# A change to a kernel

A Trainium2 kernel in Tile. Each change is traced through the code before it is run; then its result is given, and at the end why.

## The inputs

From the reference program:

~~~python
D_MODEL = 1024
BATCH = 1
SEQ = 1024
DEPTH = 2
GRID_W = 64
CTX_LEN = 256
EPS = 1e-6
N_MOD = 6
A_HEADS = 8
A_KV_HEADS = 2
A_GROUP = A_HEADS // A_KV_HEADS
A_HEAD_DIM = 64
A_WIDTH = A_HEADS * A_HEAD_DIM
A_KV_WIDTH = A_KV_HEADS * A_HEAD_DIM
A_SCALE = A_HEAD_DIM ** -0.5
ROPE_THETA = 10000.0
ROPE_FREQS = A_HEAD_DIM // 4
Q_BLOCK = 128
B_GROUPS = 4
B_WIDTH = D_MODEL // 2
B_GROUP_DIM = B_WIDTH // B_GROUPS
POOL_WINDOWS = (2, 4, 8, 16)
EVEN_IN = A_WIDTH + 2 * A_KV_WIDTH + B_WIDTH
EVEN_OUT = A_WIDTH + B_WIDTH
C_HEADS = 16
C_HEAD_DIM = D_MODEL // C_HEADS
C_WIDTH = C_HEADS * C_HEAD_DIM
C_SCALE = C_HEAD_DIM ** -0.5
NA_ROWS_MAX = 8
NA_COLS = 16
N_GROUPS = 4
E_PER_GROUP = 8
N_EXPERTS = N_GROUPS * E_PER_GROUP
TOP_K = 2
D_EXPERT = D_MODEL // 2
MOE_BLOCK = 128
kernel_name = 'hybrid_gqa_pool_natten_hmoe_diffusion'
_drawn_inputs = setup_inputs
def setup_inputs(seed: int = 0) -> dict:
    key = jax.random.key(seed)
    ks = iter(jax.random.split(key, 32))
    n_even = (DEPTH + 1) // 2
    n_odd = DEPTH // 2
    D = D_MODEL
    def nrm(shape, scale):
        return jax.random.normal(next(ks), shape, jnp.float32) * scale
    return {
        'x': nrm((BATCH, SEQ, D), 1.0),
        'c': nrm((BATCH, D), 1.0),
        'ctx': nrm((BATCH, CTX_LEN, D), 1.0),
        'c_ctx': nrm((D,), 1.0),
        'ada_w': nrm((DEPTH, D, N_MOD * D), 0.5 * D ** -0.5),
        'ada_b': nrm((DEPTH, N_MOD * D), 0.02),
        'norm_mix_g': 1.0 + nrm((DEPTH, D), 0.1),
        'norm_ffn_g': 1.0 + nrm((DEPTH, D), 0.1),
        'even_w_in': nrm((n_even, D, EVEN_IN), D ** -0.5),
        'even_w_out': nrm((n_even, EVEN_OUT, D), EVEN_OUT ** -0.5),
        'a_q_gain': 1.0 + nrm((n_even, A_HEAD_DIM), 0.1),
        'a_k_gain': 1.0 + nrm((n_even, A_HEAD_DIM), 0.1),
        'pool_w': nrm((n_even, B_GROUPS, B_GROUP_DIM, B_GROUP_DIM), B_GROUP_DIM ** -0.5),
        'pool_scale': 1.0 + nrm((n_even, B_WIDTH), 0.1),
        'odd_w_in': nrm((n_odd, D, 3 * C_WIDTH), D ** -0.5),
        'odd_w_out': nrm((n_odd, C_WIDTH, D), C_WIDTH ** -0.5),
        'na_rel_bias': nrm((n_odd, C_HEADS, 2 * NA_ROWS_MAX - 1, 2 * NA_COLS - 1), 0.5),
        'moe_w_group': nrm((DEPTH, D, N_GROUPS), D ** -0.5),
        'moe_b_group': nrm((DEPTH, N_GROUPS), 0.01),
        'moe_w_expert': nrm((DEPTH, D, N_EXPERTS), D ** -0.5),
        'moe_b_expert': nrm((DEPTH, N_EXPERTS), 0.01),
        'moe_w1': nrm((DEPTH, N_EXPERTS, D, D_EXPERT), D ** -0.5),
        'moe_w3': nrm((DEPTH, N_EXPERTS, D, D_EXPERT), D ** -0.5),
        'moe_w2': nrm((DEPTH, N_EXPERTS, D_EXPERT, D), D_EXPERT ** -0.5),
        'final_g': 1.0 + nrm((D,), 0.1),
    }
def setup_inputs(seed=0):
    import zlib
    import numpy as np
    out = dict(_drawn_inputs(seed))
    spreads = {}
    factors = {'a_q_gain': 8.0,
     'a_k_gain': 8.0,
     'na_rel_bias': 4.161,
     'moe_b_group': 19.508,
     'moe_b_expert': 7.968}
    for name, (base, spread) in spreads.items():
        noise = np.random.default_rng([zlib.crc32(name.encode()), seed]).standard_normal(out[name].shape)
        drawn = base * np.exp(spread * noise) if base else spread * noise
        out[name] = jnp.asarray(drawn.astype(out[name].dtype))
    for name, factor in factors.items():
        out[name] = (out[name] * factor).astype(out[name].dtype)
    return out
~~~

## The kernel

This version passes the check below. Parts that the changes do not touch are left out, as marked.

~~~python
from contextlib import ExitStack
import numpy as np
import concourse.bacc as bacc
import concourse.bass as bass
import concourse.tile as tile
from concourse import bass_utils, mybir
F32 = mybir.dt.float32
F32R = mybir.dt.float32r
BF = mybir.dt.bfloat16
I32 = mybir.dt.int32
AF = mybir.ActivationFunctionType
ALU = mybir.AluOpType
# ... lines 13 to 15 left out
P = 128
D = 1024
KD = D // P
S = 1024
LC = 256
NT_LAT = S // P
NT_CTX = LC // P
NT = NT_LAT + NT_CTX
# ... lines 24 to 28 left out
NE = 32
# ... lines 30 to 32 left out
NIF = 5
# ... lines 34 to 37 left out
NCOL = NE + NOVER
# ... lines 39 to 42 left out
class Route:
    def __init__(self, net, l, tiles, es):
        self.net, self.nc, self.tiles, self.n, self.l, self.es = net, net.nc, tiles, len(tiles), l, es
# ... lines 46 to 68 left out
    def choose(self, i):
# ... lines 70 to 72 left out
        T = lambda shape, name, d=F32: self.p2.tile([P] + shape, d, name=name)
# ... lines 74 to 113 left out
    def rank(self, i):
# ... lines 115 to 121 left out
        R = self.p2.tile([P, 2, P], BF, name="R1")
        for c in range(2):
            v.tensor_scalar(R[:, c], self.iota128, self.rk[:, i, c:c + 1], None, op0=ALU.is_equal)
        self.late[i] = self.late[i], R
    def place(self, i):
        rh, R = self.late.pop(i)
        for c in range(2):
            self.nc.tensor.matmul(self.tb, R[:, c], rh[:, c], start=i == 0 and c == 0, stop=i == self.n - 1 and c == 1)
    def rows(self, tb, c0, n):
# ... lines 131 to 140 left out
        v.tensor_copy(net.pidx[:, c0:c0 + n], tv)
# ... lines 142 to 144 left out
    def extra(self):
# ... lines 146 to 148 left out
        T = lambda shape, name, d=F32: p.tile([P] + shape, d, name=name)
# ... lines 150 to 181 left out
        R = T([n2, P], "R", BF)
        v.tensor_tensor(R, bc(self.iota128[:, None, :], [n2, P]), bc(rm[:, :, None], [n2, P]), op=ALU.is_equal)
# ... lines 184 to 192 left out
        for i in range(n2):
            nc.tensor.matmul(tb, R[:, i], rh[:, :, i], start=i == 0, stop=i == n2 - 1)
# ... lines 195 to 202 left out
    def runs(self):
        out = []
        for i, t in enumerate(self.tiles):
# ... lines 206 to 208 left out
            else:
                out.append((i, (t, 1)))
        return out
class Net:
# ... lines 213 to 232 left out
    def pool(self, name, bufs, space=None, side=None):
        kw = {"space": space} if space is not None else {}
        if side is not None:
            kw["side"] = side
# ... lines 237 to 239 left out
    def load_raw(self, src, pool=None):
        r = (pool or self.raw).tile([P, 2048], F32, name="raw")[:, :src.shape[1]]
        self.nc.sync.dma_start(r, src)
# ... lines 243 to 255 left out
    def split(self, hi, lo, src, rest=None):
        self.nc.scalar.activation(hi, src, AF.Copy)
        (rest or self.nc.vector).tensor_tensor(lo, src, fr(hi), op=ALU.subtract)
# ... lines 259 to 266 left out
    def ada_chunk(self, l, j):
        nc, ps = self.nc, self.aps
        acc = ps.tile([P, 512], F32, name="ada_acc", tag=self.atag)
        for kk in range(2):
            raw = self.load_raw(self.A["ada_w"][l, j, kk]).rearrange("p (k f) -> p k f", f=512)
            for k in range(4):
                cs = slice(32 * k, 32 * k + 32)
# ... lines 274 to 289 left out
    def l0_proj(self):
# ... lines 291 to 294 left out
        with ExitStack() as es:
# ... lines 296 to 307 left out
            for k in range(KD):
                r = self.load_raw(A["even_w_in"][k * P:(k + 1) * P, :])
                h = w1.tile([P, 1280], F32R, name=f"wh{k}")
                lo = w1.tile([P, 1280], F32R, name=f"wl{k}")
                self.split(h, lo, r)
                wh.append(h)
                wl.append(lo)
# ... lines 315 to 323 left out
            def turn(t, x):
                side = 0 if t < NT_LAT else 1
                hh = hp.tile([P, KD, P], F32R, name="hh")
                hl = hp.tile([P, KD, P], F32R, name="hl")
                for g in range(2):
# ... lines 329 to 333 left out
                    for i in range(4):
                        k = g * 4 + i
                        nc.vector.tensor_scalar(f[:, i], tp[:, i], self.amp[:, 0, 0, k, side:side + 1],
                                                self.modT[0][:, k, side:side + 1], op0=ALU.mult, op1=ALU.add)
                    self.split(hh[:, g * 4:g * 4 + 4], hl[:, g * 4:g * 4 + 4], f)
                return hh, hl
            def product(hh, hl):
                outs = []
                for nm, w0, w1_ in (("q", 0, 512), ("kv", 512, 768), ("u", 768, 1280)):
                    o = ps.tile([P, w1_ - w0], F32, name=nm + "_ps")
                    n = 0
                    for k in range(KD):
                        for a, b in ((hh, wh[k]), (hl, wh[k]), (hh, wl[k])):
                            nc.tensor.matmul(o, a[:, k], b[:, w0:w1_], start=n == 0, stop=n == 23)
                            n += 1
                    outs.append(o)
# ... lines 350 to 371 left out
    def l0_heads(self, t, q, kv, p1, p2, sm):
# ... lines 373 to 391 left out
        if lat:
# ... lines 393 to 395 left out
            src = qf.rearrange("p h (a b f) -> p h a b f", a=2, b=2)
            for hs, he, ti in ((0, 8, 2), (8, 10, 3)):
                tb = tabs[:, ti].rearrange("p (a b f) -> p a b f", a=2, b=2)
                for b in range(2):
                    nc.vector.tensor_tensor(sn[:, hs:he, :, b, :], src[:, hs:he, :, 1 - b, :],
# ... lines 401 to 442 left out
    def l0_pool(self, p1, psp):
# ... lines 444 to 456 left out
        inner = slice(U0, UW - 8)
        for g in range(4):
# ... lines 459 to 479 left out
            parts = (U0, 512, pair[:, 0]), (U0 + 512, 512, pair[:, 1]), (U1, LC, small)
            for c0, n, hi_lo in parts:
# ... lines 482 to 484 left out
            for c0, n, hi_lo in parts:
# ... lines 486 to 504 left out
    def side_rows(self, l, side, pool, psp):
        m = self.modT[l]
        return (self.row(pool, psp, m[:, 16:24, side], "row_g1"),
                self.row(pool, psp, self.amp[:, l, 1, :, side], "row_a2"),
                self.row(pool, psp, m[:, 24:32, side], "row_s2"))
    def resident(self, pool, w, name):
        hi, lo = [], []
        for k in range(KD):
# ... lines 513 to 517 left out
            hi.append(h)
            lo.append(lw)
        return hi, lo
    def out_tile(self, l, t, lhs, wh, wl, x, rows, p2, sm, ops):
# ... lines 522 to 524 left out
        for hf in range(2):
            cs = slice(hf * 512, (hf + 1) * 512)
            o = ops.tile([P, 512], F32, name="op", tag="op")
            n = 0
            last = 3 * len(lhs) - 1
            for k, (ah, al) in enumerate(lhs):
                for a, b in ((ah, wh[k]), (al, wh[k]), (ah, wl[k])):
                    nc.tensor.matmul(o, a, b[:, cs], start=n == 0, stop=n == last)
# ... lines 533 to 556 left out
    def l0_attn(self):
        nc, tc, A = self.nc, self.tc, self.A
        with ExitStack() as es:
# ... lines 560 to 577 left out
            def scores(u, g):
# ... lines 579 to 584 left out
                for a in range(c0, NT * P, 512):
                    b = min(a + 512, NT * P)
                    for hl in range(2):
                        nc.tensor.matmul(sp[:, a - c0:b - c0], u["qt"][:, h, :], KT[:, u["kv"], hl, a:b], start=hl == 0, stop=hl == 1)
# ... lines 589 to 595 left out
            def expo(u, g, p, nm):
                nk = u["nk"]
                nc.scalar.activation(p[:, :nk], p[:, :nk], AF.Exp, bias=nm, scale=-1.0, accum_out=u["sums"][:, g:g + 1])
                u["ps"].append(p)
            def turn(u, n, maxed=None):
                kt = u["kts"][n]
                tp = psp.tile([P, 4, P], F32, name="p_tp", tag="tp")
                cs = slice(kt * P - u["c0"], kt * P - u["c0"] + P)
# ... lines 604 to 608 left out
                if maxed is not None:
                    maxed.append(least(*maxed.pop()))
# ... lines 611 to 624 left out
            def close2(u):
# ... lines 626 to 628 left out
                for e in range(2):
                    me = slice(64 * e, 64 * e + 64)
                    nc.vector.tensor_tensor(u["oth"][me], u["acc"][me, e::2, :], u["oth"][me], op=ALU.add)
            def close3(u):
                t, kv = u["t"], u["kv"]
                rbs = p2.tile([P, 2, P], F32, name="rbs")
                for e in range(2):
                    me = slice(64 * e, 64 * e + 64)
# ... lines 637 to 639 left out
            for t in order:
                lat = t < NT_LAT
                c0 = 0 if lat else S
                for kv in range(AKV):
                    units.append({"t": t, "kv": kv, "c0": c0, "nk": NT * P - c0, "kts": order if lat else [8, 9], "ps": [],
# ... lines 645 to 647 left out
            for v, u in zip(units, units[1:]):
                m = len(v["kts"])
                for g in range(4):
                    due.setdefault(max(at + min(AT[g] * m // 10, m - 4 - 2), -4), []).append((u, g))
                at += m
            late = {}
            for i in range(-4, len(steps) + 4):
# ... lines 655 to 658 left out
                elif got is None:
                    got = []
                    for k, (u, g) in enumerate(due[i]):
                        x = scores(u, g)
                        if k < len(due[i]) - 1:
                            expo(*least(*x))
                        else:
                            got = [x]
                for f in late.pop(i, []):
                    f()
                if i + 4 < len(steps):
                    turn(*steps[i + 4], got or None)
                elif got:
                    got = [least(*got[0])]
                if i >= 0 and got:
                    late.setdefault(i + 1, []).append(lambda x=got[0]: expo(*x))
                if 0 <= i < len(steps):
                    u, n = steps[i]
                    values(u, n)
                    if n == len(u["kts"]) - 1:
                        for d, f in ((1, close1), (2, close2), (3, close3)):
                            late.setdefault(i + d, []).append(lambda f=f, u=u: f(u))
                    if u["t"] < NT_LAT:
                        next(mixer, None)
            for _ in mixer:
                pass
    def mix_out(self, l, halves, w_out, xsrc, tiles, route):
        nc, tc, A = self.nc, self.tc, self.A
        with ExitStack() as es:
            pl = lambda name, bufs, **k: es.enter_context(self.pool(f"{name}{l}", bufs, **k))
            p1 = pl("pe_1", 1)
            p2 = pl("pe_2", 2)
            sm = pl("pe_s", 2)
            psp = pl("pe_tp", 2, space=PSUM)
            ops = pl("pe_op", 4, space=PSUM)
            if l == 0:
                self.atag = "op"
                self.ae = pl("ada_e", 1)
                self.aps = ops
            wr = p1.tile([P, KD, P], F32, name="wr")
            with tc.issue_after(self.after):
                nc.sync.dma_start(wr, A["wr"][l].rearrange("(k p) f -> p k f", p=P))
                wh, wl = self.resident(p1, w_out, "wo")
            h2s = []
            n = len(tiles)
            for i in range(n + 3):
                if i < n:
                    t = tiles[i]
                    if t in (8, 0):
                        rows = self.side_rows(l, 0 if t < NT_LAT else 1, p1, psp)
                    x = p2.tile([P, D], F32, name="x")
                    nc.sync.dma_start(x, xsrc(t))
                    lhs = []
                    for j, half in enumerate(halves):
                        src = half(t)
                        w = src.shape[1]
                        ah = p2.tile([P, w, P], F32R, name=f"ah{j}")
                        al = p2.tile([P, w, P], F32R, name=f"al{j}")
                        self.split(ah, al, src)
                        lhs += [(ah[:, k], al[:, k]) for k in range(w)]
                    h2s.append(self.out_tile(l, t, lhs, wh, wl, x, rows, p2, sm, ops))
                if l == 0 and 1 <= i <= 4:
                    self.ada_chunk(*self.ada_todo.pop(0))
                if 1 <= i < n + 1:
                    self.logits(l, tiles[i - 1], h2s[i - 1], p1, psp, ops, wr)
                    route.choose(i - 1)
                if 2 <= i < n + 2:
                    route.rank(i - 2)
                if 3 <= i:
                    route.place(i - 3)
    def route_setup(self):
        c = self.const
        self.wts = c.tile([P, NT, 2], F32, name="wts")
        self.pidx = c.tile([P, NCOL], I32, name="pidx")
        self.tidx = c.tile([P, NCOL], I32, name="tidx")
        self.elist = c.tile([1, NOVER], I32, name="elist")
        self.nover = c.tile([1, 1], I32, name="nover")
    def moe(self, l, route, rt):
        nc, tc, A = self.nc, self.tc, self.A
        self.y_d = self.dram.tile([2 * NT * P, D], F32, name=f"y_d{l}")
        with ExitStack() as es:
            pl = lambda name, bufs, **k: es.enter_context(self.pool(f"{name}{l}", bufs, **k))
            R = "right"
            hl = pl("mo_hl", 6, side=R)
            px = pl("mo_x", 1, side=R)
            tps = pl("mo_tp", 3, space=PSUM, side=R)
            hps = pl("mo_h", 1, space=PSUM, side=R)
            xg = []
            for i in range(2):
                g = px.tile([P, D], F32, name=f"xg{i}")
                nc.gpsimd.memset(g, 0.0)
                xg.append(g)
            xs = [[px.tile([P, KD, P], F32R, name=f"x{n}{i}") for n in "hl"] for i in range(2)]
            hbs = [px.tile([P, DE], F32, name=f"hb{i}") for i in range(2)]
            more = pl("mo_raw", 2, side=R)
            turns = [-1]
            def piece(src, early=False):
                turns[0] += 1
                r = self.load_raw(src, more if turns[0] % 6 >= 4 else None)
                h = hl.tile([P, 2048], F32R, name="m_hi")
                lo = hl.tile([P, 2048], F32R, name="m_lo")
                for c in range(0, 2048, 1024):
                    cs = slice(c, c + 1024)
                    nc.scalar.activation(h[:, cs], r[:, cs], AF.Copy)
                    (nc.gpsimd if early else nc.vector).tensor_tensor(lo[:, cs], r[:, cs], fr(h[:, cs]), op=ALU.subtract)
                return h, lo
            class Weights:
                def __init__(self, src):
                    self.src, self.have = src, {}
                def __call__(self, nm, pc, early=False):
# ... lines 769 to 776 stand in the diff
                e = nc.values_load(self.elist[0:1, at], engines=(mybir.EngineType.SP,), min_val=0, max_val=NE - 1)
                return Weights(lambda w, pc: w[l, bass.ds(e, 1), pc].rearrange("a p f -> (a p) f"))
            def gather(x, gi):
                nc.gpsimd.indirect_dma_start(out=x, out_offset=None, in_=self.h2_d[:, :],
                                             in_offset=bass.IndirectOffsetOnAxis(ap=gi, axis=0),
                                             bounds_check=NT * P - 1, oob_is_err=False)
            def turn(n, x=None):
                x = xg[n % NXG] if x is None else x
                xh, xl = xs[n % 2]
                for g in range(2):
                    tp = tps.tile([P, 4, P], F32, name="x_tp", tag="tp")
                    for j in range(4):
                        k = g * 4 + j
                        nc.tensor.transpose(tp[:, j, :], x[:, k * P:(k + 1) * P], self.ident)
                    self.split(xh[:, g * 4:g * 4 + 4], xl[:, g * 4:g * 4 + 4], tp)
            def fetch(n):
                gather(xg[n % NXG], self.tidx[:, n:n + 1])
            def hidden(nm):
                return hps.tile([P, DE], F32, name="h_" + nm, bufs=2 if nm == "w1" else 1)
            def up(o, w, nm, pc, i):
                xh, xl = xs[i]
                wh, wl = w(nm, pc)
                for kk in range(4):
                    k = pc * 4 + kk
                    cs = slice(kk * DE, (kk + 1) * DE)
                    for n, (a, b) in enumerate(((xh, wh), (xl, wh), (xh, wl))):
                        nc.tensor.matmul(o, a[:, k, :], b[:, cs], start=k == 0 and n == 0, stop=k == 7 and n == 2)
            def gate(o1):
                sl = px.tile([P, DE], F32, name="sl", bufs=2)
                nc.scalar.activation(sl, o1, AF.Silu)
                return sl
            def mid(o3, sl, i):
                nc.vector.tensor_tensor(hbs[i], o3, sl, op=ALU.mult)
            def turn_mid(i):
                tp = tps.tile([P, 4, P], F32, name="b_tp", tag="tp")
                for j in range(4):
                    nc.tensor.transpose(tp[:, j, :], hbs[i][:, j * P:(j + 1) * P], self.ident)
                bh = p2.tile([P, 4, P], F32R, name="bh")
                bl = p2.tile([P, 4, P], F32R, name="bl")
                self.split(bh, bl, tp)
                return bh, bl
            def down(y, w, bh, bl, hf):
                yo = yps.tile([P, 512], F32, name=f"yo{hf}", bufs=1)
                n = 0
                for pc in range(2):
                    wh, wl = w("w2", pc)
                    for kk in range(2):
                        k = pc * 2 + kk
                        cs = slice(kk * D + hf * 512, kk * D + hf * 512 + 512)
                        for a, b in ((bh, wh), (bl, wh), (bh, wl)):
                            nc.tensor.matmul(yo, a[:, k, :], b[:, cs], start=n == 0, stop=n == 11)
                            n += 1
                cs = slice(hf * 512, hf * 512 + 512)
                if g2 is None:
                    nc.scalar.activation(y[:, cs], yo, AF.Copy)
                else:
                    nc.vector.tensor_tensor(y[:, cs], yo, g2[:, cs], op=ALU.mult)
            prev = []
            def scatter(y, si, free=False):
                st = nc.gpsimd.indirect_dma_start(out=self.y_d[:, :], out_offset=bass.IndirectOffsetOnAxis(ap=si, axis=0),
                                                  in_=y, in_offset=None, bounds_check=2 * NT * P - 1, oob_is_err=False)
                if free:
                    for q in prev:
                        tc.declare_no_dep(st.ins, q, reason="other rows")
                    prev.append(st.ins)
            def block(i, w, last=None, nxt=None, ahead=None, steps=None):
                step = lambda: steps and next(steps, None)
                o1 = hidden("w1")
                w("w1", 0), w("w1", 1)
                for pc in range(2):
                    w("w3", pc)
                    up(o1, w, "w1", pc, i)
                    step()
                sl = gate(o1)
                if last:
                    w2 = last[0]
                    w2("w2", 0)
                    bt = turn_mid(1 - i)
                o3 = hidden("w3")
                up(o3, w, "w3", 0, i)
                step()
                if last:
                    w2("w2", 1)
                up(o3, w, "w3", 1, i)
                mid(o3, sl, i)
                if nxt is not None:
                    turn(nxt)
                step()
                if last:
                    second(last, bt, ahead)
            def second(last, bt, ahead=None, y=None):
                w2, si, free = last
                y = p2.tile([P, D], F32, name="y") if y is None else y
                for hf in range(2):
                    if ahead:
                        ahead("w1", hf)
                    down(y, w2, *bt, hf)
                scatter(y, si, free)
            def close(i, last, y=None):
                second(last, turn_mid(i), y=y)
            with tc.manual_schedule():
                ws = [expert(e) for e in range(NE)]
                for pc in range(2):
                    ws[0]("w1", pc, early=True)
                route.first()
                for i in range(2):
                    fetch(i)
                for pc in range(2):
                    ws[0]("w3", pc)
                turn(0)
                for pc in range(2):
                    ws[1]("w1", pc, early=True)
                ws[1]("w3", 0, early=True)
                block(0, ws[0], nxt=1, steps=route.extra())
                rt.close()
                p1 = pl("mo_1", 1)
                p2 = pl("mo_2", 2)
                yps = pl("mo_y", 2, space=PSUM)
                g2 = self.row(p1, tps, self.modT[l][:, 40:48, 0], "row_g2") if l else None
                for i in range(2, NXG):
# ... lines 897 to 922 stand in the diff
                    gi = p1.tile([P, 1], I32, name="gi")
                    si = p1.tile([P, 1], I32, name="si")
                    with tc.For_i(NIF, nov, 1) as i:
                        nc.vector.tensor_copy(gi, self.tidx[:, bass.ds(i + NE, 1)])
                        nc.vector.tensor_copy(si, self.pidx[:, bass.ds(i + NE, 1)])
                        x = wide()
                        nc.gpsimd.memset(x, 0.0)
                        gather(x, gi)
                        turn(0, x)
# ... lines 932 to 938 stand in the diff
            self.nc.sync.dma_start(self.xpair, self.x_d[t // 2].rearrange("(k p) f -> p k f", p=P))
        return self.xpair[:, t % 2]
    def expert_rows(self, t, pool):
        ys = []
        for c in range(2):
            y = pool.tile([P, D], F32, name=f"cy{c}", tag=f"cy{c}")
            o = (c * NT + t) * P
            self.nc.sync.dma_start(y, self.y_d[o:o + P, :])
            ys.append(y)
        return ys
    def l1_proj(self):
        nc, tc, A = self.nc, self.tc, self.A
        dt = lambda sh, n: self.dram.tile(sh, F32, name=n)
        self.q1_d = dt([16, P, S], "q1_d")
        self.k1_d = dt([16, 2, HD, NT * P], "k1_d")
        self.v1_d = dt([16, P, NT, P], "v1_d")
        self.x1_d = [dt([P, D], f"x1_d{i}") for i in range(NT_LAT)]
        order = [8, 9] + list(range(8))
        with ExitStack() as es:
            pl = lambda name, bufs, **k: es.enter_context(self.pool(name, bufs, **k))
            hlp = [pl("pc_hl0", 8)]
            p1 = pl("pc_1", 1)
            p2 = pl("pc_2", 2)
            sm = pl("pc_s", 2)
            psp = pl("pc_tp", 3, space=PSUM)
            psm = pl("pc_mm", 4, space=PSUM)
            hh = p1.tile([P, KD, NT * P], F32R, name="h1h")
            hl = p1.tile([P, KD, NT * P], F32R, name="h1l")
            def weights(j):
                wh, wl = [], []
                for kk in range(2):
                    r = self.load_raw(A["odd_w_in"][j, kk]).rearrange("p (k f) -> p k f", f=512)
                    for k in range(4):
                        h = hlp[0].tile([P, 512], F32R, name="w1_hi")
                        lo = hlp[0].tile([P, 512], F32R, name="w1_lo")
                        self.split(h, lo, r[:, k], nc.gpsimd if j == 2 and k % 2 else nc.vector)
                        wh.append(h)
                        wl.append(lo)
                hlp.reverse()
                return wh, wl
            def rows(t, x, y, y1):
                nc.scalar.activation(y, y, AF.Copy, scale=self.wts[:, t, 0:1])
                nc.vector.scalar_tensor_tensor(y1, y1, self.wts[:, t, 1:2], y, op0=ALU.mult, op1=ALU.add)
                nc.vector.tensor_tensor(y1, y1, g2, op=ALU.mult)
                nc.gpsimd.tensor_tensor(x, x, y1, op=ALU.add)
                ss = sm.tile([P, 1], F32, name="ss3")
                nc.scalar.activation(y, x, AF.Square, accum_out=ss)
                rs = self.rstd(sm, ss, 1, D, "r3")
                nc.scalar.activation(y, x, AF.Copy, scale=rs)
                return t, y
            def turn(t, y):
                side = 0 if t < NT_LAT else 1
                for g in range(2):
                    tp = psp.tile([P, 4, P], F32, name="h1_tp", tag="tp")
                    f = pr.tile([P, 4, P], F32, name="f1", bufs=2)
                    for i in range(4):
                        k = g * 4 + i
                        nc.tensor.transpose(tp[:, i, :], y[:, k * P:(k + 1) * P], self.ident)
                    for i in range(4):
                        k = g * 4 + i
                        nc.vector.tensor_scalar(f[:, i], tp[:, i], self.amp[:, 1, 0, k, side:side + 1],
                                                self.modT[1][:, k, side:side + 1], op0=ALU.mult, op1=ALU.add)
                    cs = (slice(None), slice(g * 4, g * 4 + 4), slice(t * P, (t + 1) * P))
                    self.split(hh[cs], hl[cs], f)
            def product(t, kind, wh, wl):
                ts_ = slice(t * P, (t + 1) * P)
                o = psm.tile([P, 512], F32, name="o1")
                n = 0
                for k in range(KD):
                    for a, b in ((hh, wh), (hl, wh), (hh, wl)):
                        nc.tensor.matmul(o, a[:, k, ts_], b[k], start=n == 0, stop=n == 23)
                        n += 1
                ov = o.rearrange("p (h d) -> p h d", d=HD)
                st = p2.tile([P, 8, 2, HD], F32R, name="st")
                if kind == 0:
                    nc.scalar.activation(st[:, :, 0], ov, AF.Copy, scale=HD ** -0.5)
                    nc.vector.scalar_tensor_tensor(st[:, :, 1], ov, HD ** -0.5, fr(st[:, :, 0]), op0=ALU.mult, op1=ALU.subtract)
                else:
                    self.split(st[:, :, 0], st[:, :, 1], ov)
                return st
            def store(t, j, st):
                kind, h0 = j // 2, j % 2 * 8
                ts_ = slice(t * P, (t + 1) * P)
# ... lines 1022 to 1035 left out
            with self.pool("pc_r", 4) as pr, tc.manual_schedule(engines={mybir.EngineType.SP}):
                for n in range(-LEAD, len(order) + 3):
                    if n + LEAD < len(order):
                        t = order[n + LEAD]
                        x = self.residual(t)
                        loaded.append((t, x, *self.expert_rows(t, pr)))
                    if n + LEAD == 0:
                        w = weights(2)
                    if 0 <= n < len(order):
# ... lines 1045 to 1047 left out
                        ahead.append(rows(*loaded[n]))
# ... lines 1049 to 1066 left out
    def l1_attn(self, aT):
# ... lines 1068 to 1070 left out
        with ExitStack() as es:
# ... lines 1072 to 1107 left out
            def scores(u, j):
                q, k, v, b = u["ops"]
                T = u["hf"] * 4 + j
# ... lines 1111 to 1113 left out
                for o, ks in ((sp[:, 256:512], slice(S, S + LC)), (sp[:, c0:c0 + (k1 - k0 + 1) * P], slice(k0 * P, (k1 + 1) * P))):
# ... lines 1115 to 1129 left out
                u["p"].append(p)
            def turn(u, j):
                T = u["hf"] * 4 + j
                p = u["p"][j]
                lo = 1 if T == 0 else 0
                hi = 2 if T == 7 else 3
                tp = t_ps.tile([P, 3, P], F32, name="tpl", tag="tp")
                for i in range(lo, hi):
                    nc.tensor.transpose(tp[:, i, :], p[:, 256 + (i - lo) * P:256 + (i - lo + 1) * P], self.ident)
                cs = slice(2 + lo, 2 + hi)
                self.split(u["pth"][:, j, cs], u["ptl"][:, j, cs], tp[:, lo:hi])
# ... lines 1141 to 1146 left out
            def values(u):
# ... lines 1148 to 1150 left out
                for cb in range(2):
                    for pt in (u["pth"], u["ptl"]):
                        mm.append((acc, v[:, 8 + cb], pt[:, :, cb, :]))
                for kt in range(max(4 * hf - 1, 0), min(4 * hf + 4, 7) + 1):
# ... lines 1155 to 1157 left out
                    for pt in (u["pth"], u["ptl"]):
                        src = bass.AP(tensor=pt.tensor, offset=pt.offset + off, ap=[list(pt.ap[0]), [512, nq], [1, P]])
                        mm.append((acc[:, (q0 - 4 * hf) * P:(q1 - 4 * hf + 1) * P], v[:, kt], src))
# ... lines 1161 to 1166 left out
                me, ot = slice(64 * e, 64 * e + 64), slice(64 - 64 * e, 128 - 64 * e)
# ... lines 1168 to 1181 left out
            for h in range(16):
                for hf in range(2):
                    units.append({"h": h, "hf": hf, "p": [], "sums": None})
# ... lines 1185 to 1203 left out
    def final(self):
        nc, tc, A = self.nc, self.tc, self.A
        with ExitStack() as es:
# ... lines 1207 to 1211 left out
            with tc.manual_schedule(engines={mybir.EngineType.SP}):
                xs, rows = [], []
                for t in range(NT_LAT):
                    xs.append(self.residual(t))
                    rows.append(self.expert_rows(t, p3))
# ... lines 1217 to 1231 left out
    def run(self):
# ... lines 1233 to 1239 left out
        R = "right"
        with ExitStack() as es:
            pl = lambda name, bufs, **k: es.enter_context(self.pool(name, bufs, **k))
            bp = ExitStack()
            self.uT = bp.enter_context(self.pool("uTp", 1, side=R)).tile([P, 4, UW], F32, name="uT")
            for a, b in ((0, U0), (U0 + S, U1), (U1 + LC, UW)):
                nc.gpsimd.memset(self.uT[:, :, a:b], 0.0)
            self.ae = pl("ada_e", 1, side=R)
            self.atag = "ada_acc"
            self.aps = pl("ada_ps", 2, space=PSUM, side=R)
            self.acp = pl("ada_c", 1, side=R)
# ... lines 1251 to 1255 left out
        self.aT = bp.enter_context(self.pool("aTp0", 1, side=R)).tile([P, 4, S + LC], F32, name="aT")
# ... lines 1257 to 1264 left out
        bp.close()
        self.moe(0, route, rt)
        self.l1_proj()
        with self.pool("aTp", 1, side=R) as ap:
# ... lines 1269 to 1276 left out
        self.es.close()
# ... lines 1278 to 1289 left out
def icnt_table():
    out = np.zeros((4, 2, 8), np.float32)
    for g in range(4):
        w = 2 << g
        for e, t in ((0, np.arange(8)), (1, LC - 8 + np.arange(8))):
            lo, hi = np.clip(t - w // 2, 0, LC), np.clip(t - w // 2 + w, 0, LC)
            out[g, e] = np.float32(1.0) / (hi - lo).astype(np.float32)
# ... lines 1297 to 1377 left out
~~~

## The check

Each version is built for the chip and then run in the instruction-level simulator with its race detector on. The run must end, and the outputs must be finite and agree with the reference within bounds. A version can fail by a data race, a semaphore race, a deadlock, NaN or inf, wrong values, a read of memory that it has not written, or a refusal by the build. The simulator fills memory that was never written with NaN and refuses most reads of bytes that still belong to an earlier tile. Tile gives a tile its slot at its first write; tiles of one tag take their slots in the order in which the code first writes them, while other ready work may be reordered; a deadlock over slots is found when the kernel is built.

## Change 1, to the kernel above

~~~diff
--- before.py
+++ after.py
@@ -769,8 +769,6 @@
                     if (nm, pc) not in self.have:
                         self.have[nm, pc] = piece(self.src(A["moe_" + nm], pc), early)
                     return self.have[nm, pc]
-                def again(self):
-                    return Weights(self.src)
             def expert(e):
                 return Weights(lambda w, pc: w[l, e, pc])
             def listed(at):
@@ -897,26 +895,30 @@
                     xg.append(p1.tile([P, D], F32, name=f"xg{i}"))
                     nc.gpsimd.memset(xg[i], 0.0)
                     fetch(i)
+                ws.append(None)
                 for e in range(1, NE):
                     fetch(e + NXG - 1)
-                    block(e % 2, ws[e], (ws[e - 1], self.pidx[:, e - 1:e], True), e + 1, ws[e + 1] if e + 1 < NE else None)
+                    block(e % 2, ws[e], (ws[e - 1], self.pidx[:, e - 1:e], True), e + 1, ws[e + 1])
                 fetch(NE + NXG - 1)
                 nov = nc.values_load(self.nover[0:1, 0:1], min_val=0, max_val=NOVER)
-                def chain(i, w):
+                def chain(i, w, cur):
                     c = NE + i
-                    last = self.pidx[:, c - 1:c], False
+                    last = w, self.pidx[:, c - 1:c], False
+                    for pc in range(2):
+                        w("w2", pc)
                     if i == NIF:
-                        close(1 - c % 2, (w.again(), *last))
+                        close(1 - c % 2, last)
                         rest()
                         return
                     with tc.If(nov > i) as cond:
                         if i + NXG < NIF:
                             fetch(c + NXG)
-                        cur = listed(slice(i, i + 1))
-                        block(c % 2, cur, (w.again(), *last), c + 1 if i + 1 < NIF else None)
-                        chain(i + 1, cur)
+                        more_ = i + 1 < NIF
+                        nxt = listed(slice(i + 1, i + 2)) if more_ else None
+                        block(c % 2, cur, last, c + 1 if more_ else None)
+                        chain(i + 1, cur, nxt)
                     with cond.Else():
-                        close(1 - c % 2, (w.again(), *last))
+                        close(1 - c % 2, last)
                 def wide():
                     return self.raw.tile([P, 2048], F32, name="raw")[:, :D]
                 def rest():
@@ -932,7 +934,7 @@
                         w = listed(bass.ds(i, 1))
                         block(0, w)
                         close(0, (w, si, False), wide())
-                chain(0, ws[NE - 1])
+                chain(0, ws[NE - 1], listed(slice(0, 1)))
     def residual(self, t):
         if t % 2 == 0:
             self.xpair = self.raw.tile([P, 2048], F32, name="raw").rearrange("p (k f) -> p k f", f=D)
~~~

### Trace

1. The diff, hunk by hunk.
- Hunk 1 removes `Weights.again`, which built a new `Weights` with an empty `have` cache.
- Hunk 2a appends `None` to `ws` and passes `ws[e + 1]` as `ahead` without the conditional.
- Hunk 2b gives `chain` a third argument `cur`. `last` now carries `w` itself. `w("w2", pc)` for pc 0 and 1 is traced at the top of `chain`, before `tc.If`. This touches tags `m_hi` and `m_lo` (pool `mo_hl`, 6 slots each) and tag `raw` (pools `self.raw` and `more`).
- Hunk 2c moves `listed(...)` one level ahead: `nxt = listed(slice(i + 1, i + 2))`, a `values_load` of `elist` into an SP register. Both `close` calls and `block` use the cached `w`.
- Hunk 3 traces `listed(slice(0, 1))` before `chain(0, ...)`, outside every `If`.

2. Hunk 2a. `ws` has 32 entries and index 32 is `None`. At e = 1 `ahead` is `ws[2]`, at e = 30 it is `ws[31]`, at e = 31 it is `None`, as before. `chain(0, ws[NE - 1], ...)` still names `ws[31]`. The trace is identical.

3. What `again` did. `__call__` loads a piece only `if (nm, pc) not in self.have`. With `again()` each branch loaded its own w2 pieces inside the branch that read them. Now `w("w2", pc)` creates them once in the enclosing scope, and both `block(..., last, ...)` in the `If` and `close(..., last)` in the `Else` hit the cache. Is a cached tile read in a branch that did not write it? At level 0 the write is unconditional. At level i ≥ 1 the write lies in level i−1's `If` body, which encloses both readers. Every read is dominated by its write. Before `chain`, `ws[31]` holds only w1 and w3, because `block(1, ws[31], (ws[30], ...))` loads w2 of `ws[30]`. Both w2 pieces of `ws[31]` are therefore new at level 0.

4. Slots of `m_hi` in the main loop, for scale (`m_lo` is the same). On entry to `block` for expert e, w1.0 and w1.1 are live through `ahead`. `w("w3", 0)` makes 3, `up(o1, w, "w1", 0, i)` frees one, `w("w3", 1)` makes 3, and the second `up` frees one. `w2("w2", 0)` makes 3, `up` on w3.0 frees one, `w2("w2", 1)` makes 3, and `up` on w3.1 leaves 2. In `second`, `ahead("w1", 0)` makes 3 and `ahead("w1", 1)` makes 4. `down` for hf = 1 reads both w2 pieces last, which leaves 2. The peak is 4 of 6. At e = 31 there is no `ahead`, so nothing is live after the block.

5. Slots at level 0 after the change. `w("w2", 0)` and `w("w2", 1)` take 2 slots. Their last readers are the `down` matmuls at the end of `block` in the `If`, or in the `Else`. Inside the `If`, `block(0, cur, last, 33)` has no `ahead`, so `w("w1", 0), w("w1", 1)` make 4 and `w("w3", 0)` makes 5. `w("w3", 1)` makes at most 6. `w2("w2", 0)` and `w2("w2", 1)` are cache hits. Even with no early release the block needs 6 of 6, so `block` itself completes.

6. The step into level 1. `chain(1, cur, nxt)` is traced inside level 0's `If` and writes two new pieces, w2.0 and w2.1 of `cur`. These need two free slots. `cur`'s w1 and w3 pieces were created in this body and last read by `up` in this body, so four slots free. The new pieces fit whether or not level 0's w2 pair has been released.

7. When is level 0's pair released? The tiles are created before `with tc.If(nov > i) as cond:` and read both in the `If` and in `with cond.Else(): close(1 - c % 2, last)`. A Tile tile is released after all its accessors, and an `If`/`Else` is scheduled as one unit against the code outside it. The `Else` readers are traced after the whole `If` body, and that body contains `chain(i + 1, cur, nxt)` with every deeper level. A slot is a fixed address chosen at build time. Level 0's pair therefore holds 2 slots across levels 1 to 5.

8. Level 1's `If` (i = 1, c = 33). Held from outside: level 0's pair and level 1's pair, 4 slots. Level 1's pair is also read in level 1's `Else`. `block` writes w1.0 and w1.1, making 6. `w("w3", 0)` needs a seventh. The only slots that can free are w1's. In `for pc in range(2): w("w3", pc); up(o1, w, "w1", pc, i)`, the write of w3.0 precedes the matmuls that free w1.0, under `tc.manual_schedule()`. The writes run on ACT and DVE and the matmuls on PE. If PE proceeds independently, w3.0 takes w1.0's slot after `up` pc 0, and w3.1 takes w1.1's. This level is either stuck already or passes with no margin.

9. Level 2's `If` (i = 2, c = 34). Supposing level 1 passed, `chain(2, ...)` writes its w2 pair into the two slots that w3 freed. Three pairs are now held: 6 of 6. `block`'s first line `w("w1", 0)` needs a slot of `m_hi`. Every holder has a reader in an `Else` that comes after the body now being scheduled, and that body cannot finish without the slot. This is a cycle. `NIF = 5`, so levels 0 to 4 all have an `If`, and all are built whatever `nover` is at run time. Level 3's own pair would be tiles 7 and 8. The old code created no piece that spanned a branch, because `again()` loaded inside each branch.

10. `raw` tiles of the hoisted pieces. Each `r` is written by `dma_start` and read by the copy and subtract in the same scope, so it is released before the `If`. The `turns` rotation shifts, which alters only the pool picked.

11. The early `values_load`. `listed(slice(0, 1))` now reads `elist[0]` even when `nov` is 0, and level i reads `elist[i + 1]` when `nov` may equal i + 1. The writer of `elist` is in omitted lines, so it is not known whether those entries are written or lie in 0..31. The weight DMAs that use `e` run only under `nov > i` for their own index: `block` in level i's `If`, and w2 at the top of level i + 1, inside the same `If`. The register is loaded one level earlier. A fault in the `elist` values read would arise at run time, after the build.

12. Indices. `pidx[:, c - 1:c]`, `c % 2`, `fetch(c + NXG)` and `nxt` for `turn` are unchanged. At i = 5, `w` is the weights of `elist[4]` and `cur` is `None`, unused before `return`.

13. Weighing. Values and write-before-read of the weights hold. The hoisted w2 pairs stay live across nested `If` bodies, two per level, against 6 slots per tag, so slots run out at level 1 or at the latest level 2. That is independent of data and is met when the kernel is built, ahead of the possible `elist` read. The forecast is a deadlock over `m_hi`/`m_lo` slots.

Verdict before the run: it deadlocks (chance of passing: 17 in 100).

### Result

The version deadlocked.

~~~text
DeadlockException: Deadlock detected!
Tile m_hi_13034 (needed by I-13017, BassTileConditionalBlock from kernel.py::913) is waiting for a slot of tag 'm_hi' (without tag= or offset=, a tile's tag is its name) of pool 'mo_hl0' (bufs=6); only 4 of that tag's slots are held (by m_hi_12833, m_hi_12841, m_hi_13003, m_hi_13011), but this control-flow block can't start until as many are free as its body uses.
If the tiles on a line above must be live at the same time, raise bufs= for their tag or give some of them another tag.
  line 1375, in kernel: nc = build(arrays)
  line 1370, in build: with tile.TileContext(nc, schedule_with_timeline_sim=True) as tc:
~~~

## Trying a fix

Steps 7 and 8 found it: of 6 slots of m_hi in mo_hl0, the 4 held are the w2 pairs of levels 0 and 1, each created before its If and read inside it and in its Else, so the block at line 913, likely level 1's If, cannot start. Each pair's readers must end before its If.

~~~diff
--- before.py
+++ after.py
@@ -907,17 +907,15 @@
                     for pc in range(2):
                         w("w2", pc)
+                    close(1 - c % 2, last)
                     if i == NIF:
-                        close(1 - c % 2, last)
                         rest()
                         return
-                    with tc.If(nov > i) as cond:
+                    with tc.If(nov > i):
                         if i + NXG < NIF:
                             fetch(c + NXG)
                         more_ = i + 1 < NIF
                         nxt = listed(slice(i + 1, i + 2)) if more_ else None
-                        block(c % 2, cur, last, c + 1 if more_ else None)
+                        block(c % 2, cur, None, c + 1 if more_ else None)
                         chain(i + 1, cur, nxt)
-                    with cond.Else():
-                        close(1 - c % 2, last)
                 def wide():
                     return self.raw.tile([P, 2048], F32, name="raw")[:, :D]
~~~

Both paths needed the same close, so it now runs once before the If. No m_hi or m_lo tile then spans a branch; a body's `block` call itself makes 4 m_hi pieces, against 6 slots. The w2 hoist and listed lookahead stay, while the previous block's down product no longer overlaps the next block. The main risk is the early elist read, which may meet an entry beyond nover outside 0..31. Register lifetimes are a smaller one. Chance of passing: 77 in 100.

The patched version passed the check.

The run confirms that the build's deadlock is gone and the values hold in the simulator; the patched version was not run on a chip. The patch cures the fault. It gives up the interleaving of the earlier expert's second half with the next block, because instructions outside an `If` cannot be interleaved with those inside it. "Each pair's readers must end before its If" is too strong: loading w2 separately in each branch also avoids the held pairs. "Likely level 1's If" rests on reading the message.

## Why change 1 failed

The message says what stopped this block: it can't start until as many slots of the tag are free as its body uses. Two free slots do not cover a body that, by the trace's count, uses w1.0, w1.1, w3.0 and w3.1.

Before the change, `w.again()` loaded w2 inside each branch, so no w2 piece was held when an `If` was entered.

On a chip. The build stops while the instructions are being ordered, so no program exists and nothing reaches a chip.

The trace in hindsight. The forecast was right. Step 7 decided it: the hoisted pairs stay held across nested bodies because they are created before the `If` and read inside it and in its `Else`. Of step 8's two outcomes, "stuck already" is the one that occurred, likely at level 1, since the block needs its body's slots free at entry. Step 9's six-of-six cycle was not reached. Step 4 misses one piece on entry at e = 1: w3.0 of `ws[1]` was loaded before the loop. Its peak of 4 still stands.

Step 7 rested on assumed release behaviour, which the message supports. Step 11 rested on left-out lines. The patched version keeps the early `listed` reads and passed, so they caused no failure with the inputs of this check.

To carry over. When a tile's creation is hoisted above a `tc.If` whose branches read it, count the slots of its tag held at each nested block's entry. As the message puts it, the block can't start until as many are free as its body uses.
